# Two-layer modulated trunk with latent attention and convolution features

A Trainium2 kernel in Tile, and a series of changes to it. Each change is traced through the code, then its result is given.

For each layer the kernel runs `tokens`, which walks 18 token tiles in a software pipeline of named steps and writes split queries, keys and values to DRAM, then `features`, `attention` and `project`. Wide products are taken as three F32R matmuls over high and low parts that accumulate in one PSUM tile. In `attention` each job covers 512 queries of one head, and in layer 0 a head's last job also covers its 256 context queries: PE forms scores for pairs of key tiles in `sc`, ScalarE takes `Exp`, VectorE sums in `acc`, and PE accumulates values in `po`, with the negated row maximum entering as row 96 of `Q`. PSUM is shared by tags "a" to "e" with 3, 2, 1, 1 and 1 slots. Tile derives the waits between engines and the slot turns from the accesses in code order.

## The inputs

The reference program's inputs, by name, type and shape:

~~~text
x: float32 [1, 2048, 1024]
c: float32 [1, 1024]
ctx: float32 [1, 256, 1024]
c_ctx: float32 [1024]
norm_w: float32 [2, 1024]
w_mod: float32 [2, 1024, 3072]
b_mod: float32 [2, 3072]
w_in: float32 [2, 1024, 2720]
q_norm_w: float32 [2, 256]
w_uq: float32 [2, 256, 768]
kv_norm_w: float32 [2, 128]
w_ukv: float32 [2, 128, 1024]
q_head_norm_w: float32 [2, 96]
k_head_norm_w: float32 [2, 96]
sc_conv_w: float32 [2, 3, 256]
cf_conv_w: float32 [2, 31, 256]
cf_conv_b: float32 [2, 256]
cf_ln_w: float32 [2, 256]
cf_ln_b: float32 [2, 256]
cf_pw_w: float32 [2, 256, 256]
cf_pw_b: float32 [2, 256]
w_out: float32 [2, 1024, 1024]
~~~

## The kernel

This version passes the check below. Parts that the changes do not touch are left out, as marked.

~~~python
from contextlib import ExitStack, nullcontext
import numpy as np
import concourse.bass as bass
import concourse.tile as tile
from concourse import mybir
from concourse._compat import with_exitstack
F32 = mybir.dt.float32
F32R = mybir.dt.float32r
I32 = mybir.dt.int32
AF = mybir.ActivationFunctionType
ALU = mybir.AluOpType
AX = mybir.AxisListType
PSUM = bass.MemoryType.PSUM
DRAM = bass.MemoryType.DRAM
P = 128
D = 1024
KD = 8
SEQ = 2048
CTX = 256
NT = SEQ + CTX
NTT = NT // P
DEPTH = 2
H = 8
NOPE, ROPE, DV, QK = 64, 32, 64, 96
QR, KVR = 256, 128
TOK = QR + KVR + ROPE
EPS, LN_EPS = 1e-6, 1e-5
CK = 31
ZC = 15 + SEQ + 30 + CTX + 15
PC = 1 + SEQ + 2 + CTX + 1
V_NORM, V_BMOD, V_QN, V_KN, V_QH, V_KH, V_CB, V_LW, V_LB, V_PB, V_SC, V_CF = 0, 8, 32, 34, 35, 36, 37, 39, 41, 43, 45, 51
NV = 51 + 62
C_GA, C_SI, C_SB, C_SCC, C_GB, C_A, C_G, C_GC = 416, 928, 1184, 1440, 1696, 1952, 2208, 2464
FEAT = []
# ... lines 35 to 40 left out
WV = 1
PRI = {}
MY = 3
ZV = 255
MV = 0
MD = 2
NE = 2
AE = 8
WM = (0,0,0,1,2,2,2,2)
SPV = 7
ZF = 4
PS = (0,0)
PF = 0
FT = ','.split(',')
FW = 2
B = dict(sg=4, nqk=4, rawt=3, ch=2, cl=2, junk=2, vs=2, krt=2)
B1 = dict(B)
BL = (B, B1)
RR = 3
UV = 1
TAGS = dict(L="a", U0="a", V="a", U1="b", U2="b", K0="c", K1="e", Q0="e", Q1="c", T="a", s="d", U0e="d", Ve="d", K0e="d", U1e="b")
TAGS1 = dict(L="a", U0="a", V="a", U1="b", U2="b", K0="c", K1="d", Q0="e", Q1="d", T="e", s="a", U0e="b", Ve="e", U2e="d", U1e="c", Q0e="e", K1e="b", K0e="b", Q1e="c")
PM = 0
AV = 8
SEQP = "".split()
GA = 5
PO = 80
CE = 1
EE = 1
ME = 1
FM = 16
BES = (3.9, 1.9)
BEL = (6, 3)
AM = 14
STEPS = "K0 L R M0 T m m U0 M1 U1 U2 C0 K1 C1 C2 Q1 m m V S m Q0 m C3 m W m N1 q1 q0 N0 m m k1 r k0".split()
STEPS1 = "K1 L m m U0 R M0 m T r U1 C0 C1 Q0 U2 S m C2 K0 C3 N1 m m Q1 m q1 k0 m k1 q0 V m N0 W m".split()
@with_exitstack
def trunk(ctx: ExitStack, tc: tile.TileContext, ins, out):
    nc = tc.nc
    V, S, G, PE = nc.vector, nc.scalar, nc.gpsimd, nc.tensor
    def pool(stack, name, **kw):
        return stack.enter_context(tc.tile_pool(name=name, bufs=kw.pop("bufs", 1), **kw))
    cst = pool(ctx, "cst")
    ps = pool(ctx, "ps", space=PSUM)
    dr = pool(ctx, "dr", space=DRAM)
    def psum(tag, name):
        return ps.tile([P, 512], F32, tag=tag, name=name, bufs={"a": 3, "b": 2}.get(tag, 1))
    rinv = [cst.tile([P, NTT, H], F32, name=f"rinv{l}") for l in range(DEPTH)]
# ... lines 89 to 94 left out
    idr = cst.tile([P, P], F32R, name="idr")
# ... lines 96 to 99 left out
    onr = cst.tile([P, P], F32R, name="onr")
# ... lines 101 to 104 left out
    vec = cst.tile([P, DEPTH, NV], F32, name="vec")
    nc.sync.dma_start(vec, ins["vec"])
    cs = cst.tile([P, 16, ROPE], F32, name="cs")
    sn = cst.tile([P, 16, ROPE], F32, name="sn")
    wr = cst.tile([P, DEPTH, 4, ROPE], F32, name="wr")
    s4 = cst.tile([P, KD, 4], F32R, name="s4")
# ... lines 111 to 115 left out
    def tables():
        nc.sync.dma_start(wr, ins["wr"])
        nc.sync.dma_start(cs, ins["cs"])
        nc.sync.dma_start(sn, ins["sn"])
    rstd = cst.tile([P, NT], F32, name="rstd")
    mod = [cst.tile([P, 24, 2], F32, name=f"mod{l}") for l in range(DEPTH)]
    gain = [cst.tile([P, KD, 2], F32, name=f"gain{l}") for l in range(DEPTH)]
    rcol = rinv[1][:, :, 0:1]
    mx = [cst.tile([P, 4, 97], F32R, name=f"mx{i}") for i in range(2)]
# ... lines 125 to 129 left out
    kn_d = [dr.tile([H, NOPE, NTT, 2, P], F32, name=f"kn_d{l}") for l in range(DEPTH)]
    kr_d = [dr.tile([H, ROPE + 1, NTT, 2, P], F32, name=f"kr_d{l}") for l in range(DEPTH)]
    q_d = [dr.tile([H, QK, NTT, 2, P], F32, name=f"q_d{l}") for l in range(DEPTH)]
    v_d = [dr.tile([H, P, NTT, P], F32, name=f"v_d{l}") for l in range(DEPTH)]
    sga_d = [dr.tile([512, NT], F32, name=f"sga_d{l}") for l in range(DEPTH)]
    sgc_d = [dr.tile([256, NT], F32, name=f"sgc_d{l}") for l in range(DEPTH)]
    o_d = [dr.tile([H, P, NT], F32, name=f"o_d{l}") for l in range(DEPTH)]
    y_d = [dr.tile([512, NT], F32, name=f"y_d{l}") for l in range(DEPTH)]
    x1_d = dr.tile([D, NT], F32, name="x1_d")
    xs = [ins["xT"], x1_d]
    xg_d = dr.tile([D, NT], F32, name="xg_d")
# ... lines 141 to 152 left out
    def rsqrt_short(y, v, tmp):
        def root():
            V.reciprocal(tmp, v)
            S.activation(y, tmp, AF.Sqrt)
        return [
            root,
            lambda: V.tensor_tensor(tmp, y, y, op=ALU.mult),
            lambda: V.scalar_tensor_tensor(tmp, tmp, -0.5, v, op0=ALU.mult, op1=ALU.mult),
            lambda: V.scalar_tensor_tensor(y, tmp, 1.5, y, op0=ALU.add, op1=ALU.mult),
        ]
    def split(hi, lo, src, by=None):
        S.copy(hi, src)
        (by or G).tensor_tensor(lo, src, hi.bitcast(F32), op=ALU.subtract)
    def mm3(out_, ahi, alo, bhi, blo, first, last):
        PE.matmul(out_, lhsT=ahi, rhs=bhi, start=first, stop=False)
        PE.matmul(out_, lhsT=ahi, rhs=blo, start=False, stop=False)
        PE.matmul(out_, lhsT=alo, rhs=bhi, start=False, stop=last)
    def halves(l, j, ws, hi, lo, by=None):
        n = KD // len(ws)
        for i, w in enumerate(ws):
            nc.sync.dma_start(w, ins["w_mod"][l, i * n * P : (i + 1) * n * P, j * P : (j + 1) * P].rearrange("(k p) n -> p k n", p=P))
        for i, w in enumerate(ws):
            split(hi[:, i * n : (i + 1) * n], lo[:, i * n : (i + 1) * n], w, by)
        return hi, lo
    def modulation(l, js, parts, row, turn="a"):
        n = len(js)
        pm = psum("b", "pm")
        for i in range(n):
            ws = parts(i)
            for k in range(KD):
                for x in ws:
                    PE.matmul(pm[0:4, i * P : (i + 1) * P], lhsT=s4[:, k] if len(ws) == 2 else s4w[:, k], rhs=x[:, k], start=k == 0 and x is ws[0], stop=k == KD - 1 and x is ws[-1])
        V.tensor_copy(row, pm[0:4, 0 : n * P])
        pt = psum(turn, "pt")
        for i in range(n):
            PE.transpose(out=pt[:, 4 * i : 4 * i + 4], in_=row[:, i * P : (i + 1) * P], identity=idn[0:4, 0:4])
        out = mod[l][:, js[0] : js[0] + n, :]
        pt = pt[:, 0 : 4 * n].rearrange("p (j s) -> p j s", s=4)
        V.tensor_tensor(out, pt[:, :, 2:4], vec[:, l, V_BMOD + js[0] : V_BMOD + js[0] + n].unsqueeze(2).to_broadcast([P, n, 2]), op=ALU.add)
        V.tensor_tensor(out, pt[:, :, 0:2], out, op=ALU.add)
    def whole(j, w):
        w = w[0] if isinstance(w, list) else w
        nc.sync.dma_start(w, ins["w_mod"][0, :, j * P : (j + 1) * P].rearrange("(k p) n -> p k n", p=P))
        return (w,)
    def gains(l):
        V.scalar_tensor_tensor(gain[l], mod[l][:, 8:16, :], 1.0, vec[:, l, V_NORM : V_NORM + 8].unsqueeze(2).to_broadcast([P, KD, 2]), op0=ALU.add, op1=ALU.mult)
    def tokens(l, start):
        es = ExitStack()
        xp = pool(es, f"Tx{l}", reuse_waits="tile")
        wp = pool(es, f"Tw{l}", reuse_waits="tile")
        hp = pool(es, f"Th{l}", reuse_waits="tile")
        up = pool(es, f"Tu{l}", reuse_waits="tile")
        tp = pool(es, f"T{l}", reuse_waits="tile")
        wt_hi = wp.tile([P, KD, TOK], F32R, name="wt_hi")
        wt_lo = wp.tile([P, KD, TOK], F32R, name="wt_lo")
        sw = up.tile([P, 2, TOK], F32, name="sw")
        hw = up.tile([P, 1], F32, name="hw")
        def weights():
            rs = []
            for k in range(0, KD, 4):
                r = xp.tile([P, KD, 256], F32, tag="x", name="rw", bufs=XB).rearrange("p k t -> p (k t)")[:, : 4 * TOK].rearrange("p (k c) -> p k c", c=TOK)
                rs.append(r)
                for i in (0, 2):
                    nc.sync.dma_start(r[:, i : i + 2], ins["w_in"][l, (k + i) * P : (k + i + 2) * P, 0:TOK].rearrange("(k p) c -> p k c", p=P))
            for k in range(0, KD, 2):
                split(wt_hi[:, k : k + 2, :], wt_lo[:, k : k + 2, :], rs[k // 4][:, k % 4 : k % 4 + 2], V if WV else None)
        def weights2():
            r = hp.tile([P, KD, 256], F32, tag="hh", name="ru", bufs=2).rearrange("p k t -> p (k t)")[:, :1536].rearrange("p (k c) -> p k c", k=2)
            ru = hp.tile([P, KD, 256], F32, tag="hl", name="ru", bufs=2).rearrange("p k t -> p (k t)")[:, :1024].rearrange("p (h two d) -> p h two d", two=2, d=64)
            nc.sync.dma_start(r, ins["w_uq"][l].rearrange("(k p) c -> p k c", p=P))
            nc.sync.dma_start(ru, ins["w_ukv"][l].rearrange("p (h two d) -> p h two d", two=2, d=64))
            yield
            for lo, hi, raw, v in ((uk_lo, uk_hi, ru, V_KN), (uq_lo[:, 0], uq_hi[:, 0], r[:, 0], V_QN), (uq_lo[:, 1], uq_hi[:, 1], r[:, 1], V_QN + 1)):
                V.tensor_scalar(raw, raw, vec[:, l, v : v + 1], None, op0=ALU.mult)
                split(hi, lo, raw, V if UV else None)
            V.tensor_tensor(hw, vec[:, l, V_QH : V_QH + 1], vec[:, l, V_KH : V_KH + 1], op=ALU.mult)
            nc.sync.dma_start(kr_d[l][:, ROPE].rearrange("h n z t -> h (n z t)"), ins["one"])
            yield
            for j in range(4):
                V.tensor_tensor(tab[:, j], (cs, sn)[j % 2], wr[:, l, j, :].unsqueeze(1).to_broadcast([P, 16, ROPE]), op=ALU.mult)
        mods = [(0, j) for j in range(16, 24)] + [(1, j) for j in (*range(8, 16), *range(8))] if l == 0 else [(1, j) for j in range(16, 24)]
        landed = []
        def land():
            if mods:
                i, j = mods.pop(0)
                ws = [wp.tile([P, 4, P], F32, tag="wmod", name="wmod", bufs=3) for _ in range(2)]
                for z, w in enumerate(ws):
                    nc.sync.dma_start(w, ins["w_mod"][i, z * 512 : z * 512 + 512, j * P : (j + 1) * P].rearrange("(k p) n -> p k n", p=P))
                landed.append((i, j, ws))
        def chunk_mod():
            if not landed:
                return
            i, j, ws = landed.pop(0)
            pm = psum("d", "pm")
            for k in range(KD):
                PE.matmul(pm[:, 0:4], lhsT=ws[k // 4][:, k % 4], rhs=s4[:, k].bitcast(F32), start=k == 0, stop=k == KD - 1)
            to = mod[i][:, j, :]
            V.tensor_scalar(to, pm[:, 2:4], vec[:, i, V_BMOD + j : V_BMOD + j + 1], None, op0=ALU.add)
            V.tensor_tensor(to, pm[:, 0:2], to, op=ALU.add)
        tag = (TAGS, TAGS1)[l].get
        blocks = {}
        XB = 4 if l else 3
        def gained(b):
            s = b * 256
            j = 0 if s < SEQ else 1
            x = xp.tile([P, KD, 256], F32, tag="x", name="x", bufs=XB)
            nc.sync.dma_start(x, (xg_d if l else xs[0])[:, s : s + 256].rearrange("(k p) n -> p k n", p=P))
            yield
            if l:
                hh = hp.tile([P, KD, 256], F32R, tag="hh", name="hh", bufs=2)
                hl = hp.tile([P, KD, 256], F32R, tag="hl", name="hl", bufs=2)
                blocks[b] = (hh, hl, rcol[:, 2 * b : 2 * b + 2, 0])
                for k in range(0, KD, 2):
                    split(hh[:, k : k + 2], hl[:, k : k + 2], x[:, k : k + 2], V if b == 0 and k % 4 == 0 else None)
# ... lines 267 to 269 left out
            sq = xp.tile([P, KD, 256], F32, tag="sqx", name="sqx")
            hh = hp.tile([P, KD, 256], F32R, tag="hh", name="hh", bufs=2)
            hl = hp.tile([P, KD, 256], F32R, tag="hl", name="hl", bufs=2)
# ... lines 273 to 291 left out
            va = wp.tile([P, 2], F32, tag="va", name="va", bufs=2)
            V.tensor_scalar(va, pm[:, :2], 1.0 / D, EPS, op0=ALU.mult, op1=ALU.add)
            tm = wp.tile([P, 2], F32, tag="tm", name="tm", bufs=2)
            rx = wp.tile([P, 2], F32, tag="rx", name="rx", bufs=2)
# ... lines 296 to 301 left out
            for t in range(2):
                rep = tp.tile([P, P], F32, tag="rep", name="rep", bufs=2)
# ... lines 304 to 310 left out
        def shifts():
            sh = wp.tile([P, KD, 4], F32R, name="sh")
# ... lines 313 to 319 left out
            r = xp.tile([P, KD, 256], F32, tag="x", name="row", bufs=XB)
# ... lines 321 to 324 left out
            for j in range(2):
                pb = psum("b", "psb")
                PE.matmul(pb[:, :TOK], lhsT=sel[:, j], rhs=row, start=True, stop=True)
                S.copy(sw[:, j], pb[:, :TOK])
        def low(hh, hl, t, c0):
            pt = psum(tag("L"), "ptok")
            tt = slice(t * P, (t + 1) * P)
            for k in range(KD):
                mm3(pt[:, c0:TOK], hh[:, k, tt], hl[:, k, tt], wt_hi[:, k, c0:], wt_lo[:, k, c0:], k == 0, k == KD - 1)
            return pt
        class Tile128:
            def __init__(self, gt):
                self.gt = gt
                self.lat = gt < 16
                self.want_q = self.lat or l < DEPTH - 1
                self.ms = (1, 0) if self.want_q else (1,)
                self.g0 = 0 if self.want_q else 1
            def tag(self, k):
                tags = (TAGS, TAGS1)[l]
                return tags[k + "e"] if self.gt == NTT - 1 and k + "e" in tags else tags[k]
            def low(self):
                self.hh, self.hl, self.rx = blocks[self.gt // 2]
                self.c0 = 0 if self.want_q else QR
                self.pt = low(self.hh, self.hl, self.gt % 2, self.c0)
            def raws(self):
                c0, t, j = self.c0, self.gt % 2, 0 if self.lat else 1
                self.raw = tp.tile([P, TOK], F32, tag="rawt", name="rawt", bufs=BL[l]["rawt"])
                V.scalar_tensor_tensor(self.raw[:, c0:], self.pt[:, c0:TOK], self.rx[:, t : t + 1], sw[:, j, c0:], op0=ALU.mult, op1=ALU.add)
            def squares(self):
                self.ss = tp.tile([P, 3], F32, tag="ss", name="ss", bufs=2)
                for i, (a, e) in enumerate(((0, QR), (QR, QR + KVR), (QR + KVR, TOK))):
                    if a >= self.c0:
                        junk = tp.tile([P, QR], F32, tag="junkr", name="junkr")
                        S.activation(junk[:, : e - a], self.raw[:, a:e], AF.Square, accum_out=self.ss[:, i : i + 1])
            def turn(self):
                f0 = self.c0 // P
                px = psum(self.tag("T"), "px")
                for f in range(f0, 3):
                    PE.transpose(out=px[:, f * P : (f + 1) * P], in_=self.raw[:, f * P : (f + 1) * P], identity=idn)
                self.ch = tp.tile([P, 3, P], F32R, tag="ch", name="ch", bufs=BL[l]["ch"])
                self.cl = tp.tile([P, 3, P], F32R, tag="cl", name="cl", bufs=BL[l]["cl"])
                pxv = px[:, : 3 * P].rearrange("p (f t) -> p f t", t=P)
                S.copy(self.ch[:, f0:], pxv[:, f0:])
                V.tensor_tensor(self.cl[:, f0:], pxv[:, f0:], self.ch[:, f0:].bitcast(F32), op=ALU.subtract)
            def up_k(self):
                self.pk = psum(self.tag("U0"), "pk")
                mm3(self.pk, self.ch[:, 2], self.cl[:, 2], uk_hi[:, :, 0], uk_lo[:, :, 0], True, True)
                self.junk = {1: tp.tile([P, 768], F32, tag="junk", name="junk", bufs=BL[l]["junk"])}
                S.activation(self.junk[1][:, :512], self.pk, AF.Square)
            def up_q(self, e):
                if e == 0:
                    self.pq = []
                    self.junk[0] = tp.tile([P, 768], F32, tag="junk", name="junk", bufs=BL[l]["junk"])
                pq = psum(self.tag(f"U{e + 1}"), "pqh")
                for c in range(2):
                    mm3(pq[:, :384], self.ch[:, c], self.cl[:, c], uq_hi[:, c, e * 384 : (e + 1) * 384], uq_lo[:, c, e * 384 : (e + 1) * 384], c == 0, c == 1)
                S.activation(self.junk[0][:, e * 384 : (e + 1) * 384], pq[:, :384], AF.Square)
                self.pq.append(pq)
            def up_v(self):
                self.pv = psum(self.tag("V"), "pv")
                mm3(self.pv, self.ch[:, 2], self.cl[:, 2], uk_hi[:, :, 1], uk_lo[:, :, 1], True, True)
            def chain(self):
                ss = self.ss
                st = tp.tile([P, 2 * H + 1], F32, tag="st", name="st", bufs=2)
                sv = tp.tile([P, 2 * H + 1], F32, tag="sv", name="sv", bufs=2)
                wv = tp.tile([P, 4], F32, tag="wv", name="wv", bufs=2)
                tm = tp.tile([P, 2 * H + 1], F32, tag="tmh", name="tmh", bufs=2)
                self.hr = tp.tile([P, H], F32, tag="hr", name="hr", bufs=2)
# ... lines 393 to 413 left out
            def values(self):
                vs = tp.tile([P, H, P], F32R, tag="vs", name="vs", bufs=BL[l]["vs"])
                pvv = self.pv.rearrange("p (h d) -> p h d", d=64)
                S.activation(vs[:, :, 0:64], pvv, AF.Copy, scale=self.sv[:, 16:17])
                V.scalar_tensor_tensor(vs[:, :, 64:128], pvv, self.sv[:, 16:17], vs[:, :, 0:64].bitcast(F32), op0=ALU.mult, op1=ALU.subtract)
                nc.sync.dma_start(v_d[l][:, :, self.gt, :].rearrange("h p c -> p h c"), vs.bitcast(F32))
            def rotate_k(self):
                t1, t2 = (tab[:, 2, self.gt], tab[:, 3, self.gt]) if self.lat else (wr[:, l, 2], None)
                kr = self.raw[:, QR + KVR :]
                self.kt = tp.tile([P, 2, ROPE], F32, tag="krt", name="krt", bufs=BL[l]["krt"])
                G.tensor_tensor(self.kt[:, 0], kr, t1, op=ALU.mult)
                if t2 is not None:
                    for e in range(2):
                        G.tensor_tensor(self.kt[:, 1, 16 * e : 16 * e + 16], kr[:, 16 - 16 * e : 32 - 16 * e], t2[:, 16 * e : 16 * e + 16], op=ALU.mult)
                    G.tensor_tensor(self.kt[:, 0], self.kt[:, 0], self.kt[:, 1], op=ALU.add)
            def normed(self, m):
                if m == 1:
                    self.n = {}
                flat = self.n[m] = tp.tile([P, H * QK], F32, tag="nqk", name="nqk", bufs=BL[l]["nqk"])
# ... lines 433 to 440 left out
                tmp = tp.tile([P, H, ROPE], F32, tag="rtmp", name="rtmp", bufs=2) if self.lat else None
# ... lines 442 to 451 left out
            def out(self, m, e):
# ... lines 453 to 457 left out
                sg = tp.tile([P, 3, 2, P], F32R, tag="sg", name="sg", bufs=BL[l]["sg"])
# ... lines 459 to 478 left out
        def more(k):
            while k and ahead:
                try:
                    next(ahead[0])
                    k -= 1
                except StopIteration:
                    ahead.pop(0)
        def first(js, w, parts=None):
            for a in (0, 4):
                row = tp.tile([P, 768], F32, tag="junk", name="mrow", bufs=BL[l]["junk"])[0:4, : 4 * P]
                modulation(0, js[a : a + 4], lambda i: halves(0, js[a + i], w(a + i), *parts[(a + i) % len(parts)], V if ZV >> (a + i) & 1 else None) if parts and a + i >= ZF else whole(js[a + i], w(a + i)), row, "c")
        with start():
            if l == 0:
                pairs = [hp.tile([P, 2, KD, P], F32, tag=t, name="wm", bufs=2) for t in ("hh", "hh", "hl", "hl")]
# ... lines 493 to 498 left out
            if l == 0:
                pair = up.tile([P, 2, KD, P], F32, tag="tab", name="wm")
                spare = [[pair[:, 0]], [pair[:, 1]]]
                for t, n in (("uqh", 12), ("uql", 12), ("ukh", 8), ("ukl", 8)):
                    spare.append([up.tile([P, n, P], F32, tag=t, name="wm")[:, :KD]])
                for _ in range(2):
                    spare.append([tp.tile([P, 6, P], F32, tag="nqk", name="wm", bufs=BL[l]["nqk"])[:, :4] for _ in range(2)])
                parts = [[tp.tile([P, KD, P], F32R, tag=t, name="wm" + c, bufs=n) for c in "hl"] for t, n in (("sg", B["sg"]), ("sg", B["sg"]), ("vs", B["vs"]))]
                with tc.high_priority(offset=PF):
                    first(range(8), lambda i: spare[i], parts)
            uq_hi = up.tile([P, 2, 768], F32R, tag="uqh", name="uq_hi")
            uq_lo = up.tile([P, 2, 768], F32R, tag="uql", name="uq_lo")
            uk_hi = up.tile([P, H, 2, 64], F32R, tag="ukh", name="uk_hi")
            uk_lo = up.tile([P, H, 2, 64], F32R, tag="ukl", name="uk_lo")
            tab = up.tile([P, 4, 16, ROPE], F32, tag="tab", name="tab")
# ... lines 514 to 522 left out
        for _ in up_weights:
            pass
        nb = NT // 256
        tiles = {}
        mark = None
        land()
        for t in range(NTT + 2):
            if t == FM:
                mark = tc.cur_priority
            cur, mid, old = (tiles.get(i) if 0 <= i < NTT else None for i in (t, t - 1, t - 2))
            if t < NTT:
                if t % 2 == 0 and t // 2 not in blocks:
                    more(99)
                cur = tiles[t] = Tile128(t)
            rests = {}
            for step in (STEPS, STEPS1)[l]:
                kind, arg = step[0], int(step[1:] or 0)
                stack = ExitStack()
                if kind in PRI:
                    stack.enter_context(tc.high_priority(offset=PRI[kind]))
                if kind == "m":
                    more(1)
                elif kind == "M":
                    if arg == 0 or t < 8:
                        chunk_mod()
                        land()
                elif kind in cur_steps and cur:
                    getattr(cur, cur_steps[kind])()
                elif kind in "KQ" and old and (kind == "K" or old.want_q):
                    rests[kind.lower(), arg] = old.out(int(kind == "K"), arg)
                elif kind in "kq" and (kind, arg) in rests:
                    rests.pop((kind, arg))()
                elif kind in "UNVWC" and mid and (step not in ("U1", "U2", "N0") or mid.want_q):
                    if kind == "U":
                        mid.up_q(arg - 1) if arg else mid.up_k()
                    elif kind == "N":
                        mid.normed(arg)
                    elif kind == "V":
                        mid.up_v()
                    elif kind == "W":
# ... lines 563 to 572 left out
    def features(l, start):
        es = ExitStack()
        hp = pool(es, f"Fh{l}", reuse_waits="tile")
        wp = pool(es, f"Fw{l}", reuse_waits="tile")
        tp = pool(es, f"F{l}", reuse_waits="tile")
        x0 = pool(es, f"Fx{l}", reuse_waits="tile", side="right")
        xp = pool(es, f"Fo{l}", reuse_waits="tile", side="right")
        last = l == DEPTH - 1
        if last:
# ... lines 582 to 587 left out
        def prepare_h(gi, bi):
# ... lines 589 to 591 left out
            hh = where.tile([P, KD, n], F32R, tag="hh" + tag, name="hhf")
            hl = where.tile([P, KD, n], F32R, tag="hl" + tag, name="hlf")
            hs[gi, bi] = (hh, hl)
            for k in range(KD):
                x = x0.tile([P, 512], F32, tag="xk", name="xk", bufs=3) if gi == 0 else xp.tile([P, 512], F32, tag="xk", name="xk", bufs=2)
# ... lines 597 to 602 left out
        def prepare_w(i):
            if i >= nf * len(groups):
                return
            col = FEAT[i % nf][2]
            r = wp.tile([P, KD, P], F32, tag="wraw", name="wraw", bufs=2)
            nc.sync.dma_start(r, ins["w_in"][l, :, col : col + P].rearrange("(k p) n -> p k n", p=P))
            wh = wp.tile([P, KD, P], F32R, tag="wh", name="wh", bufs=2)
            wl = wp.tile([P, KD, P], F32R, tag="wl", name="wl", bufs=2)
            split(wh, wl, r, V if i < FW else None)
            ws[i] = (wh, wl)
# ... lines 613 to 620 left out
        z2 = tp.tile([P, 2, ZC], F32, name="z2")
        for a, e in ((0, 15), (15 + SEQ, 45 + SEQ), (45 + NT, ZC)):
            G.memset(z2[:, :, a:e], 0.0)
        halo = tp.tile([P, 2, 3], F32, name="halo")
        hv = tp.tile([P, NV], F32, name="hv")
        V.tensor_scalar(hv, vec[:, l], 0.5, None, op0=ALU.mult)
        pw_hi = tp.tile([P, 2, 256], F32R, name="pw_hi")
        pw_lo = tp.tile([P, 2, 256], F32R, name="pw_lo")
        def zcol(t):
            return t + (15 if t < SEQ else 45)
        def pointwise():
            for i in range(2):
                r = tp.tile([P, 256], F32, tag="ysc", name="pwraw", bufs=2)
                nc.sync.dma_start(r, ins["cf_pw_w"][l, i * P : (i + 1) * P, :])
                V.tensor_scalar(r, r, 0.25, None, op0=ALU.mult)
                split(pw_hi[:, i], pw_lo[:, i], r)
                yield 0.3
        def short_conv(i, s0, n, pr, bg):
# ... lines 639 to 653 left out
            for z in range(parts):
                b, f = (a + (e - a) * q // parts for q in (z, z + 1))
                y = tp.tile([P, 512], F32, tag="ysc", name="ysc", bufs=2)
# ... lines 657 to 663 left out
        def conv31(s, e):
# ... lines 665 to 677 left out
            cc = tp.tile([P, 2, 400], F32, tag="cc", name="cc", bufs=2)
# ... lines 679 to 681 left out
        WAIT = 4.0
        def normed(s, e, cc):
            n = e - s
            cost = n * 1.04e-3 + 0.07
            def total(x, name):
                hi = tp.tile([P, 2, 400], F32R, tag="zh", name="th")
                lo = tp.tile([P, 2, 400], F32R, tag="zl", name="tl")
                split(hi[:, :, :n], lo[:, :, :n], x[:, :, :n])
                yield WAIT
                pm = psum("e", name)
                for i in range(2):
                    for part in (hi, lo):
                        PE.matmul(pm[:, :n], lhsT=onr, rhs=part[:, i, :n], start=i == 0 and part is hi, stop=i == 1 and part is lo)
                return pm
# ... lines 696 to 700 left out
            sq = tp.tile([P, 2, 400], F32, tag="csq", name="csq")
# ... lines 702 to 704 left out
            va = tp.tile([P, 400], F32, tag="cva", name="cva")
            V.tensor_scalar(va[:, :n], pm[:, :n], 1.0 / 256, LN_EPS, op0=ALU.mult, op1=ALU.add)
            yield cost
            rs = tp.tile([P, 400], F32, tag="crs", name="crs")
# ... lines 709 to 711 left out
            zh = tp.tile([P, 2, 400], F32R, tag="zh", name="zh")
            zl = tp.tile([P, 2, 400], F32R, tag="zl", name="zl")
# ... lines 714 to 718 left out
            t = tp.tile([P, 2, 400], F32, tag="csq", name="csq")
# ... lines 720 to 727 left out
            for m in range(2):
                g = tp.tile([P, 400], F32, tag="sgcl", name="sgcl", bufs=2)
# ... lines 730 to 756 left out
        for gi, group in enumerate(groups):
# ... lines 758 to 761 left out
            def conv_tiles(i, s):
                key = "conv", i, s >= SEQ
                if key not in hold:
                    mine = [(a, n) for a, n in group if (a >= SEQ) == (s >= SEQ)]
                    n = sum(n for _, n in mine)
                    tag = "c" if s >= SEQ else ""
                    w = 260 if s >= SEQ else 772
                    pr = tp.tile([P, w], F32, tag="pr" + tag, name="pr", bufs=1 if tag else 2)
                    bg = tp.tile([P, w], F32, tag="bg" + tag, name="bg", bufs=1 if tag else 2)
                    hold[key] = (pr, bg, mine[0][0], n)
                return hold[key]
            def unit(f, bi):
# ... lines 774 to 781 left out
                if kind in ("g", "gb", "gc", "ga"):
                    t = wp.tile([P, 512], F32, tag="tg", name="tg", bufs=5)
# ... lines 784 to 795 left out
                elif kind == "sc":
                    t = wp.tile([P, 512], F32, tag="tg", name="tg", bufs=5)
# ... lines 798 to 842 left out
            if nextb in tasks:
                for _ in nextb:
                    pass
                tasks.remove(nextb)
        if not AM:
            mark = tc.cur_priority
        beside(1e9)
        es.close()
        return mark
    def attention(l, start):
        es = ExitStack()
        tp = pool(es, f"A{l}", reuse_waits="tile")
        vp = pool(es, f"Av{l}", reuse_waits="tile")
        op = pool(es, f"Ao{l}", reuse_waits="tile", side="right")
        hp = [pool(es, f"Aa{l}", reuse_waits="tile", side="right"), pool(es, f"Ab{l}", reuse_waits="tile")]
        last = l == DEPTH - 1
        jobs = []
        for h in range(H):
            for s in range(0, SEQ, 512):
                jobs.append([(h, s, 512, 0)])
            if not last:
                jobs[-1].append((h, SEQ, 256, 16))
        scale = QK ** -0.5
        kv = {}
        count = [0]
        def load(h):
            K = hp[h % 2].tile([97, NTT, 2, P], F32R, tag="K", name="K")
            G.dma_start(K[0:NOPE], kn_d[l][h])
            G.dma_start(K[NOPE:97], kr_d[l][h])
            Q = hp[h % 2].tile([97, NTT, 2, P], F32R, tag="Q", name="Q")
            nq_ = (SEQ if last else NT) // P
            G.dma_start(Q[0:QK, :nq_], q_d[l][h, :, :nq_])
            Vt = vp.tile([P, NTT, P], F32R, tag=f"V{h % 2}", name="Vt")
            G.dma_start(Vt, v_d[l][h])
            kv[h] = (K, Vt, Q)
        def prepare(h, s, n, k0):
            K, Vt, Q = kv[h]
            keys = [(a, min(512, NT - a)) for a in range(k0 * P, NT, 512)]
            m = mx[count[0] % 2]
            early = count[0] < NE
            count[0] += 1
            part = m
            nq = n // P
            steps = []
            def chunk(t, c, a, w):
                pm = psum("b", "pmax")
                PE.matmul(pm[:, :w], lhsT=Q[0:QK, s // P + t, 0], rhs=K[0:QK, a // P : (a + w) // P, 0], start=True, stop=True)
                V.tensor_reduce(part[:, t, c : c + 1], pm[:, :w], axis=AX.X, op=ALU.max)
            def finish():
                V.tensor_reduce(m[:, 0:nq, 96:97], part[:, 0:nq, 0 : len(keys)], axis=AX.X, op=ALU.max, negate=True)
            def turn():
                px = psum("b" if early else "e", "pmt")
                for t in range(nq):
                    PE.matmul(px[0:97, t * P : (t + 1) * P], lhsT=m[:, t, :], rhs=idr, start=True, stop=True)
                S.copy(Q[96:97, s // P : (s + n) // P, 0], px[96:97, :n].rearrange("p (a t) -> p a t", t=P))
            for t in range(nq):
                for c, (a, w) in enumerate(keys):
                    steps.append(lambda t=t, c=c, a=a, w=w: chunk(t, c, a, w))
            return steps, finish, turn
        LEAD = 3
        queue = []
        sums = [0]
        def ahead(idx, share):
            while len(sums) <= idx + 1 and len(sums) <= len(jobs):
                steps, ends = [], []
                for j in jobs[len(sums) - 1]:
                    a, finish, turn = prepare(*j)
                    steps += [[st] for st in a]
                    steps[-1].append(finish)
                    ends.append(turn)
                steps[-1] += ends
                queue.extend(steps)
                sums.append(sums[-1] + len(steps))
            if idx < len(jobs):
                goal = sums[idx] + round(share * (sums[idx + 1] - sums[idx]))
                while sums[-1] - len(queue) < goal:
                    with tc.high_priority(offset=PO):
                        for st in queue.pop(0):
                            st()
        with start():
            load(0)
            ahead(0, 1)
        late = []
        def flush():
            for st in late:
                st()
            late.clear()
        for idx, job in enumerate(jobs):
            h = job[0][0]
            if job[0][1] == (1024 if h else 512) and h + 1 < H:
                load(h + 1)
            pairs = [(j, it) for j in job for it in range(j[3], NTT, 2)]
            for pi, ((h, s, n, k0), kt0) in enumerate(pairs):
                if idx == len(jobs) - 1 and pi == len(pairs) - AE:
                    mark = tc.cur_priority
                K, Vt, Q = kv[h]
                first, final = kt0 == k0, kt0 == NTT - 2
                if first:
                    po = psum("c", "po")
                    acc = psum("d", "acc")
                p = tp.tile([P, 2, 512], F32, tag="p", name="p", bufs=4)
                ph = tp.tile([P, 2, 512], F32R, tag="ph", name="ph", bufs=3)
                pl = tp.tile([P, 2, 512], F32R, tag="pl", name="pl", bufs=3)
                scs = []
                for z in range(2):
                    kt, qt = kt0 + z, slice(s // P, (s + n) // P)
                    sc = psum("a", "sc")
                    PE.matmul(sc[:, :n], lhsT=K[0:97, kt, 0], rhs=Q[0:97, qt, 0], start=True, stop=False)
                    PE.matmul(sc[:, :n], lhsT=K[0:QK, kt, 0], rhs=Q[0:QK, qt, 1], start=False, stop=False)
                    PE.matmul(sc[:, :n], lhsT=K[0:QK, kt, 1], rhs=Q[0:QK, qt, 0], start=False, stop=True)
                    S.activation(p[:, z, :n], sc[:, :n], AF.Exp, scale=scale)
                    S.activation(ph[:, z, :n], sc[:, :n], AF.Exp, scale=scale)
                G.tensor_tensor(pl[:, :, :n], p[:, :, :n], ph[:, :, :n].bitcast(F32), op=ALU.subtract)
                flush()
                for z in range(2):
                    if first and z == 0:
                        V.tensor_copy(acc[:, :n], p[:, 0, :n])
                    else:
                        V.tensor_tensor(acc[:, :n], acc[:, :n], p[:, z, :n], op=ALU.add)
                for z in range(2):
                    at = pi + (z + 1) / 2 + LEAD
                    if at <= len(pairs):
                        ahead(idx + 1, at / len(pairs))
                    else:
                        ahead(idx + 1, 1)
                        ahead(idx + 2, (at - len(pairs)) / len(pairs))
                def products(kt0=kt0, n=n, Vt=Vt, ph=ph, pl=pl, po=po, first=first, final=final):
                    for z in range(2):
                        PE.matmul(po[:, :n], lhsT=Vt[:, kt0 + z, :], rhs=ph[:, z, :n], start=first and z == 0, stop=False)
                        PE.matmul(po[:, :n], lhsT=Vt[:, kt0 + z, :], rhs=pl[:, z, :n], start=False, stop=final and z == 1)
                def close(h=h, s=s, n=n, po=po, acc=acc):
                    accs = op.tile([P, 512], F32, tag="o", name="accs", bufs=3)
                    S.activation(accs[:, :n], acc[:, :n], AF.Copy, scale=2.0)
                    o = op.tile([P, 512], F32, tag="o", name="o", bufs=3)
                    S.copy(o[:, :n], po[:, :n])
                    nc.sync.dma_start(o_d[l][h, :, s : s + n], o[:, :n])
                    nq = n // P
                    px = psum("e", "psum_t")
                    for t in range(nq):
                        PE.transpose(out=px[:, t * P : (t + 1) * P], in_=accs[:, t * P : (t + 1) * P], identity=idn)
                    sm = tp.tile([P, 4], F32, tag="sm", name="sm", bufs=2)
                    V.tensor_reduce(sm[:, :nq], px[:, :n].rearrange("p (t k) -> p t k", k=P), axis=AX.X, op=ALU.add)
                    V.reciprocal(rinv[l][:, s // P : s // P + nq, h], sm[:, :nq])
                late.append(products)
                if final:
                    late.append(close)
        if not AE:
            mark = tc.cur_priority
        flush()
        if not last:
            gains(l + 1)
        es.close()
        return mark
    def project(l, start):
        es = ExitStack()
        last = l == DEPTH - 1
        bp = pool(es, f"Ob{l}", reuse_waits="tile")
        op = pool(es, f"Oo{l}", reuse_waits="tile", side="right")
        rp = pool(es, f"Or{l}", reuse_waits="tile", side="right")
        ap = pool(es, f"Oa{l}", reuse_waits="tile", side="right")
        wps = [pool(es, f"Ow{l}{i}", reuse_waits="tile", side="right") for i in range(3)]
        wo = {}
        def prepare_w(m):
            r = rp.tile([P, KD, P], F32, tag="wraw", name="wraw")
            nc.sync.dma_start(r, ins["w_out"][l, :, m * P : (m + 1) * P].rearrange("(k p) n -> p k n", p=P))
            where = wps[WM[m]]
            wo[m] = (where.tile([P, KD, P], F32R, tag=f"woh{m}", name="woh"), where.tile([P, KD, P], F32R, tag=f"wol{m}", name="wol"))
            split(*wo[m], r, V if m < 4 and SPV & 1 or m >= 4 and SPV & 2 else None)
# ... lines 1011 to 1015 left out
        def prepare_y(bi):
            s, n = blocks[bi]
            where = (ap, bp)[bi % 2]
            yh = where.tile([P, KD, 512], F32R, tag="yh", name="yh")[:, :, :n]
            yl = where.tile([P, KD, 512], F32R, tag="yl", name="yl")[:, :, :n]
            ys[bi] = (yh, yl)
            for k in order:
                r = rp.tile([P, 512], F32, tag="yr", name="yr", bufs=4)
                if k >= 4:
                    nc.sync.dma_start(r[:, :n], y_d[l][(k - 4) * P : (k - 3) * P, s : s + n])
                else:
                    lo = rp.tile([P, 512], F32, tag="ylo", name="ylo", bufs=2)
                    g = rp.tile([P, 512], F32, tag="yg", name="yg", bufs=2)
# ... lines 1029 to 1033 left out
                    for t in range(n // P):
                        rr = rp.tile([P, 2, 64], F32, tag="rr", name="rr", bufs=RR)
# ... lines 1036 to 1050 left out
        for bi, (s, n) in enumerate(blocks):
# ... lines 1052 to 1054 left out
            acc = None if last else rp.tile([P, 512], F32, tag="acc", name="acc")
            for i, m in enumerate(range(KD) if ahead else order):
# ... lines 1057 to 1060 left out
                x = op.tile([P, 512], F32, tag="xo", name="xo", bufs=3)
# ... lines 1062 to 1069 left out
                xg = rp.tile([P, 512], F32, tag="xg" if i % 2 else "wraw", name="xg")
# ... lines 1071 to 1078 left out
            if not last:
# ... lines 1080 to 1084 left out
                va = op.tile([P, 4], F32, tag="va", name="va")
                tm = op.tile([P, 4], F32, tag="tm", name="tm")
# ... lines 1087 to 1090 left out
                for t in range(nt):
                    rep = op.tile([P, P], F32, tag="rep", name="rep", bufs=2)
# ... lines 1093 to 1097 left out
    def since(mark):
        if mark is None:
            return nullcontext
        return lambda: tc.high_priority(offset=tc.cur_priority - mark)
# ... lines 1102 to 1110 left out
def _axial_tables():
    rows = SEQ // 64
    pos_r = np.repeat(np.arange(rows, dtype=np.float32), 64)
    pos_c = np.tile(np.arange(64, dtype=np.float32), rows)
    nf = ROPE // 4
    inv = (np.float32(10000.0) ** (-np.arange(nf, dtype=np.float32) / np.float32(nf))).astype(np.float32)
    ang = np.concatenate([pos_r[:, None] * inv, pos_c[:, None] * inv], axis=-1).astype(np.float32)
    return np.cos(ang).astype(np.float32), np.sin(ang).astype(np.float32)
def _columns(v):
    return v.reshape(DEPTH, -1, P).transpose(2, 0, 1)
def kernel(**inputs):
# ... lines 1122 to 1132 left out
    arrays["vec"] = np.ascontiguousarray(np.concatenate([
# ... lines 1134 to 1136 left out
        taps(a["sc_conv_w"]), taps(a["cf_conv_w"])], axis=2))
    wq, wk = a["q_head_norm_w"][:, NOPE:], a["k_head_norm_w"][:, NOPE:]
    swap = lambda w: np.concatenate([w[:, 16:], w[:, :16]], axis=1)
    wr = np.stack([wq, swap(wq), wk, swap(wk)], axis=1)
    arrays["wr"] = np.ascontiguousarray(np.broadcast_to(wr[None], (P, DEPTH, 4, ROPE)))
    cos, sin = _axial_tables()
    arrays["cs"] = np.ascontiguousarray(np.concatenate([cos, cos], 1).reshape(16, P, ROPE).transpose(1, 0, 2))
    arrays["sn"] = np.ascontiguousarray(np.concatenate([-sin, sin], 1).reshape(16, P, ROPE).transpose(1, 0, 2))
    arrays["idn"] = np.eye(P, dtype=f)
    arrays["one"] = np.ones((H, 2 * NT), f)
    nc = bacc.Bacc("TRN2", target_bir_lowering=False, num_devices=1)
    ins = {}
    for n, v in arrays.items():
        ins[n] = nc.dram_tensor(f"in_{n}", v.shape, mybir.dt.from_np(v.dtype), kind="ExternalInput").ap()
    out = nc.dram_tensor("out_xT", (D, SEQ), F32, kind="ExternalOutput").ap()
    with tile.TileContext(nc, schedule_with_timeline_sim=True) as tc:
        trunk(tc, ins, out)
    r = run_bass_kernel_spmd(nc, [{f"in_{n}": v for n, v in arrays.items()}], core_ids=[0])
    return np.ascontiguousarray(r.results[0]["out_xT"].T).reshape(1, SEQ, D)
~~~

## The check

Each version is built for the chip and then run in the instruction-level simulator with its race detector on. The run must end, and the outputs must be finite and agree with the reference within bounds. A version can fail by a data race (a PSUM bank conflict among them), a semaphore race, a deadlock, NaN or inf, wrong values, a read of memory that it has not written, or a refusal by the build. The simulator fills memory that was never written with NaN and refuses most reads of bytes that still belong to an earlier tile. Tile gives a tile its slot at its first write; tiles of one tag take their slots in the order in which the code first writes them, while other ready work may be reordered; a deadlock over slots is found when the kernel is built.

## Change 1, to the kernel above

~~~diff
--- before.py
+++ after.py
@@ -525,7 +525,6 @@
         nb = NT // 256
         tiles = {}
         mark = None
-        land()
         for t in range(NTT + 2):
             if t == FM:
                 mark = tc.cur_priority
@@ -855,6 +854,7 @@
         vp = pool(es, f"Av{l}", reuse_waits="tile")
         op = pool(es, f"Ao{l}", reuse_waits="tile", side="right")
         hp = [pool(es, f"Aa{l}", reuse_waits="tile", side="right"), pool(es, f"Ab{l}", reuse_waits="tile")]
+        mp = pool(es, f"Am{l}", reuse_waits="tile") if l < DEPTH - 1 else None
         last = l == DEPTH - 1
         jobs = []
         for h in range(H):
@@ -949,7 +949,8 @@
                     sc = psum("a", "sc")
                     PE.matmul(sc[:, :n], lhsT=K[0:97, kt, 0], rhs=Q[0:97, qt, 0], start=True, stop=False)
                     PE.matmul(sc[:, :n], lhsT=K[0:QK, kt, 0], rhs=Q[0:QK, qt, 1], start=False, stop=False)
-                    PE.matmul(sc[:, :n], lhsT=K[0:QK, kt, 1], rhs=Q[0:QK, qt, 0], start=False, stop=True)
+                    for r in range(3):
+                        PE.matmul(sc[:, :n], lhsT=K[32 * r : 32 * r + 32, kt, 1], rhs=Q[32 * r : 32 * r + 32, qt, 0], start=False, stop=r == 2, tile_position=(32 * r, 0))
                     S.activation(p[:, z, :n], sc[:, :n], AF.Exp, scale=scale)
                     S.activation(ph[:, z, :n], sc[:, :n], AF.Exp, scale=scale)
                 G.tensor_tensor(pl[:, :, :n], p[:, :, :n], ph[:, :, :n].bitcast(F32), op=ALU.subtract)
~~~

The change drops the `land()` call ahead of the loop in `tokens`, opens an unused pool `mp` in `attention`, and splits the third score matmul into three 32-row matmuls with a `tile_position`. Two things are to be checked: whether the three row tiles never write the one PSUM bank of `sc` at the same time, and whether the remaining `M` steps still fill every `mod` column before its first read.

The loop `for r in range(3)` issues three matmuls into `sc[:, :n]` with `tile_position` (0, 0), (32, 0) and (64, 0). Each writes 128 partitions and n = 512 columns (256 for the context queries), so all three write one whole bank or half of it. They stand next to each other on PE, write one tile from one engine, and no line puts a wait between them; only queue order relates them. Queue order fixes the sequence of starts and ends, yet matmuls on different row groups start about 4 ns apart and overlap. The Trainium skill's page "PSUM — Partial Sum Buffer" leaves it to software to keep two row tiles off one bank and quadrant. The pieces r = 0 and r = 1 therefore write the bank of `sc` concurrently.

For l = 0, `mods` holds 8 + 16 = 24 columns. `M0` runs on 20 trips and `M1` on 8, so 28 steps call `chunk_mod()`. The first finds `landed` empty, and the 25th, at t = 16, fills the last column. For l = 1, 8 columns meet 20 steps. The columns are complete; the row tiles race.

Verdict: it fails with a data race.

Result: the version failed with a data race.

~~~text
PsumBankConflict: PSUM bank conflict (core 0): PE WRITE(sc_8698) and the earlier PE WRITE(sc_8698) both use PSUM bank 6, partitions 0-31, and nothing orders them: the earlier instruction is PE instruction #4222 and engine PE is only synchronized with PE instructions through #4211. PSUM collision: two Tensor Engine matmuls from different row tiles (stationary operands at SBUF partitions 0 and 32, tiling mode 32x128) write the same PSUM bank quadrant (partitions 0-127 and 0-127) without ordering. The PE array runs different row tiles of one tiling mode concurrently; on trn2 this is NRT error 1004 (PSUM_COLLISION) at 4 or more fp32 columns per matmul and silently wrong sums at 1-2 columns. Order the two with a semaphore wait, or put them on different banks. (neuron-cc's scheduler fences such pairs, in a pass concourse does not run; Tile serializes the accesses to each PSUM bank.)
[cut]
~~~

## Change 2, to the kernel above

~~~diff
--- before.py
+++ after.py
@@ -72,8 +72,8 @@
 BES = (3.9, 1.9)
 BEL = (6, 3)
 AM = 14
-STEPS = "K0 L R M0 T m m U0 M1 U1 U2 C0 K1 C1 C2 Q1 m m V S m Q0 m C3 m W m N1 q1 q0 N0 m m k1 r k0".split()
-STEPS1 = "K1 L m m U0 R M0 m T r U1 C0 C1 Q0 U2 S m C2 K0 C3 N1 m m Q1 m q1 k0 m k1 q0 V m N0 W m".split()
+STEPS = "K0 L R T m m U0 U1 U2 C0 K1 C1 C2 Q1 m m V S m Q0 m C3 m W m N1 q1 q0 N0 m m k1 r k0".split()
+STEPS1 = "K1 L m m U0 R m T r U1 C0 C1 Q0 U2 S m C2 K0 C3 N1 m m Q1 m q1 k0 m k1 q0 V m N0 W m".split()
 @with_exitstack
 def trunk(ctx: ExitStack, tc: tile.TileContext, ins, out):
     nc = tc.nc
@@ -230,25 +230,6 @@
             yield
             for j in range(4):
                 V.tensor_tensor(tab[:, j], (cs, sn)[j % 2], wr[:, l, j, :].unsqueeze(1).to_broadcast([P, 16, ROPE]), op=ALU.mult)
-        mods = [(0, j) for j in range(16, 24)] + [(1, j) for j in (*range(8, 16), *range(8))] if l == 0 else [(1, j) for j in range(16, 24)]
-        landed = []
-        def land():
-            if mods:
-                i, j = mods.pop(0)
-                ws = [wp.tile([P, 4, P], F32, tag="wmod", name="wmod", bufs=3) for _ in range(2)]
-                for z, w in enumerate(ws):
-                    nc.sync.dma_start(w, ins["w_mod"][i, z * 512 : z * 512 + 512, j * P : (j + 1) * P].rearrange("(k p) n -> p k n", p=P))
-                landed.append((i, j, ws))
-        def chunk_mod():
-            if not landed:
-                return
-            i, j, ws = landed.pop(0)
-            pm = psum("d", "pm")
-            for k in range(KD):
-                PE.matmul(pm[:, 0:4], lhsT=ws[k // 4][:, k % 4], rhs=s4[:, k].bitcast(F32), start=k == 0, stop=k == KD - 1)
-            to = mod[i][:, j, :]
-            V.tensor_scalar(to, pm[:, 2:4], vec[:, i, V_BMOD + j : V_BMOD + j + 1], None, op0=ALU.add)
-            V.tensor_tensor(to, pm[:, 0:2], to, op=ALU.add)
         tag = (TAGS, TAGS1)[l].get
         blocks = {}
         XB = 4 if l else 3
@@ -525,7 +506,6 @@
         nb = NT // 256
         tiles = {}
         mark = None
-        land()
         for t in range(NTT + 2):
             if t == FM:
                 mark = tc.cur_priority
@@ -542,10 +522,6 @@
                     stack.enter_context(tc.high_priority(offset=PRI[kind]))
                 if kind == "m":
                     more(1)
-                elif kind == "M":
-                    if arg == 0 or t < 8:
-                        chunk_mod()
-                        land()
                 elif kind in cur_steps and cur:
                     getattr(cur, cur_steps[kind])()
                 elif kind in "KQ" and old and (kind == "K" or old.want_q):
@@ -855,6 +831,7 @@
         vp = pool(es, f"Av{l}", reuse_waits="tile")
         op = pool(es, f"Ao{l}", reuse_waits="tile", side="right")
         hp = [pool(es, f"Aa{l}", reuse_waits="tile", side="right"), pool(es, f"Ab{l}", reuse_waits="tile")]
+        mp = pool(es, f"Am{l}", reuse_waits="tile") if l < DEPTH - 1 else None
         last = l == DEPTH - 1
         jobs = []
         for h in range(H):
@@ -862,6 +839,7 @@
                 jobs.append([(h, s, 512, 0)])
             if not last:
                 jobs[-1].append((h, SEQ, 256, 16))
+        mods = [] if last else [(l, j) for j in range(16, 24)] + [(l + 1, j) for j in (*range(8, 16), *range(8), *range(16, 24))]
         scale = QK ** -0.5
         kv = {}
         count = [0]
@@ -922,6 +900,17 @@
         with start():
             load(0)
             ahead(0, 1)
+        ready = []
+        def split_mods():
+            for _ in range(min(len(mods), 2 if idx < MD else 1)):
+                i, j = mods.pop(0)
+                w = mp.tile([P, KD, P], F32, tag="wm", name="wm", bufs=2)
+                hi, lo = (mp.tile([P, KD, P], F32R, tag="wm" + c, name="wm" + c, bufs=2) for c in "hl")
+                ready.append((i, j, halves(i, j, [w], hi, lo, V if MV else None)))
+        def use_mods():
+            while ready:
+                i, j, parts = ready.pop(0)
+                modulation(i, (j,), lambda _: parts, mp.tile([4, P], F32, tag="mrow", name="mrow", bufs=2))
         late = []
         def flush():
             for st in late:
@@ -966,6 +955,10 @@
                     else:
                         ahead(idx + 1, 1)
                         ahead(idx + 2, (at - len(pairs)) / len(pairs))
+                if pi == len(pairs) // 2:
+                    split_mods()
+                if pi == len(pairs) - ME:
+                    use_mods()
                 def products(kt0=kt0, n=n, Vt=Vt, ph=ph, pl=pl, po=po, first=first, final=final):
                     for z in range(2):
                         PE.matmul(po[:, :n], lhsT=Vt[:, kt0 + z, :], rhs=ph[:, z, :n], start=first and z == 0, stop=False)
@@ -990,6 +983,7 @@
             mark = tc.cur_priority
         flush()
         if not last:
+            assert not mods and not ready
             gains(l + 1)
         es.close()
         return mark
~~~

The change moves the later modulation columns out of `tokens` and computes them in `attention`, through `split_mods`, `use_mods` and a new pool `mp`. Two things are to be checked: whether the jobs drain all of `mods` and `ready` before `gains` and `project` read `mod`, and whether the `pm` and `pt` tiles get their turns on PSUM tags "b" and "a" without a deadlock.

For l = 0, `mods` lists 8 + 24 = 32 columns, and 8 heads times 4 query blocks give 32 jobs. A job has 9 pairs, or 10 with its context part. `split_mods()` runs at pair 4 or 5 and pops two columns for `idx` 0 and 1 (`MD = 2`), then one: 4 + 28 = 32, reached at `idx` 29. `use_mods()` runs at the last pair (`ME = 1`) and empties `ready`. `gains(l + 1)` and `project` come after the loop in code, so every column is written before it is read.

On tag "b", `pm` shares 2 slots with `pmax`, whose reader is `V.tensor_reduce`, and with the first two `pmt` tiles (`NE = 2`), which `S.copy` reads; `pm` needs only `s4` and the `wmh` and `wml` tiles, two slots each for at most two columns per job, and `V.tensor_copy` into `mrow` releases it. On tag "a", `pt` follows `sc` tiles that two `Exp` activations release. Those need `p`, four slots, whose readers stand in its own pair, and `ph`, three slots, whose tile from three pairs back has its `products` flushed two pairs back. Each wait points to earlier code, so no circle closes.

Verdict: it passes the check.

Result: the version passed the check.

## Change 3, to the kernel above

~~~diff
--- before.py
+++ after.py
@@ -949,7 +949,8 @@
                     sc = psum("a", "sc")
                     PE.matmul(sc[:, :n], lhsT=K[0:97, kt, 0], rhs=Q[0:97, qt, 0], start=True, stop=False)
                     PE.matmul(sc[:, :n], lhsT=K[0:QK, kt, 0], rhs=Q[0:QK, qt, 1], start=False, stop=False)
-                    PE.matmul(sc[:, :n], lhsT=K[0:QK, kt, 1], rhs=Q[0:QK, qt, 0], start=False, stop=True)
+                    for r in range(3):
+                        PE.matmul(sc[:, :n], lhsT=K[32 * r : 32 * r + 32, kt, 1], rhs=Q[32 * r : 32 * r + 32, qt, 0], start=False, stop=r == 2, tile_position=(32 * r, 0))
                     S.activation(p[:, z, :n], sc[:, :n], AF.Exp, scale=scale)
                     S.activation(ph[:, z, :n], sc[:, :n], AF.Exp, scale=scale)
                 G.tensor_tensor(pl[:, :, :n], p[:, :, :n], ph[:, :, :n].bitcast(F32), op=ALU.subtract)
~~~

The change replaces the 96-row matmul of the low half of `K` with three 32-row matmuls placed by `tile_position` and accumulating into `sc`. Two things are to be checked: whether the three row tiles never write the one PSUM bank of `sc` at the same time, and whether their slices cover rows 0 to 95 once each at positions that match their start partitions.

After two matmuls of 97 and 96 rows, the loop `for r in range(3)` sends three matmuls to PE back to back, all with output `sc[:, :n]`. With n = 512 and 4 bytes per element that is 2 KiB per partition, one full bank, on all 128 partitions. Their stationary operands start at partitions 0, 32 and 64, so they sit on three row tiles of one 32-row tiling. Nothing separates them: they share an engine and a tile, and no semaphore wait is printed between them. PE keeps matmuls in order by start and end, but those on different row groups run at the same time, about 4 ns apart. The Trainium skill, "PSUM — Partial Sum Buffer", states that two row tiles writing one bank and quadrant collide unless software separates them. The write of r = 1 meets that of r = 0 in `sc`, at the first score of the first pair.

The slices `32 * r : 32 * r + 32` give rows 0–31, 32–63 and 64–95, which is `QK` = 96 once each, and `(32 * r, 0)` equals each start partition. The coverage is right; the concurrent writes are the fault.

Verdict: it fails with a data race.

Result: the version failed with a data race.

~~~text
PsumBankConflict: PSUM bank conflict (core 0): PE WRITE(sc_8695) and the earlier PE WRITE(sc_8695) both use PSUM bank 6, partitions 0-31, and nothing orders them: the earlier instruction is PE instruction #4222 and engine PE is only synchronized with PE instructions through #4210. PSUM collision: two Tensor Engine matmuls from different row tiles (stationary operands at SBUF partitions 0 and 32, tiling mode 32x128) write the same PSUM bank quadrant (partitions 0-127 and 0-127) without ordering. The PE array runs different row tiles of one tiling mode concurrently; on trn2 this is NRT error 1004 (PSUM_COLLISION) at 4 or more fp32 columns per matmul and silently wrong sums at 1-2 columns. Order the two with a semaphore wait, or put them on different banks. (neuron-cc's scheduler fences such pairs, in a pass concourse does not run; Tile serializes the accesses to each PSUM bank.)
[cut]
~~~

## Change 4, on top of change 2

~~~diff
--- before.py
+++ after.py
@@ -938,7 +938,8 @@
                     sc = psum("a", "sc")
                     PE.matmul(sc[:, :n], lhsT=K[0:97, kt, 0], rhs=Q[0:97, qt, 0], start=True, stop=False)
                     PE.matmul(sc[:, :n], lhsT=K[0:QK, kt, 0], rhs=Q[0:QK, qt, 1], start=False, stop=False)
-                    PE.matmul(sc[:, :n], lhsT=K[0:QK, kt, 1], rhs=Q[0:QK, qt, 0], start=False, stop=True)
+                    for r in range(3):
+                        PE.matmul(sc[:, :n], lhsT=K[32 * r : 32 * r + 32, kt, 1], rhs=Q[32 * r : 32 * r + 32, qt, 0], start=False, stop=r == 2, tile_position=(32 * r, 0))
                     S.activation(p[:, z, :n], sc[:, :n], AF.Exp, scale=scale)
                     S.activation(ph[:, z, :n], sc[:, :n], AF.Exp, scale=scale)
                 G.tensor_tensor(pl[:, :, :n], p[:, :, :n], ph[:, :, :n].bitcast(F32), op=ALU.subtract)
~~~

The change divides the last of the three score matmuls into three matmuls over 32 partitions each, with `tile_position` set to each slice's start. Two things are to be checked: whether the pieces add to the sum that the two earlier matmuls left in `sc`, with `stop` only on the last, and whether matmuls on different row tiles are kept from accessing that PSUM bank together.

The matmul of `K[0:97, kt, 0]` has `start=True` and writes every column of `sc[:, :n]` on 128 partitions; the next one adds with `start=False`. The three new pieces also carry `start=False`, take rows 0–31, 32–63 and 64–95 of the low half of `K` against the same rows of `Q`, and set `stop` only at r = 2. Together they are the 96-row product, so as a sum the group is complete.

Each piece is placed at `(32 * r, 0)`, so the three lie on row tiles 0, 32 and 64, and each writes n = 512 columns (256 for context) of the same bank and the same four quadrants. No instruction or wait stands between them; their only order is PE's queue. That order does not keep the first out of the bank while the second writes, because matmuls on different row groups overlap with starts about 4 ns apart. The Trainium skill's "PSUM — Partial Sum Buffer" page names this pair as a collision that software must prevent. Pieces r = 0 and r = 1 write `sc` together with nothing separating them, which is a race.

Verdict: it fails with a data race.

Result: the version failed with a data race.

~~~text
PsumBankConflict: PSUM bank conflict (core 0): PE WRITE(sc_8338) and the earlier PE WRITE(sc_8338) both use PSUM bank 6, partitions 0-31, and nothing orders them: the earlier instruction is PE instruction #4030 and engine PE is only synchronized with PE instructions through #4019. PSUM collision: two Tensor Engine matmuls from different row tiles (stationary operands at SBUF partitions 0 and 32, tiling mode 32x128) write the same PSUM bank quadrant (partitions 0-127 and 0-127) without ordering. The PE array runs different row tiles of one tiling mode concurrently; on trn2 this is NRT error 1004 (PSUM_COLLISION) at 4 or more fp32 columns per matmul and silently wrong sums at 1-2 columns. Order the two with a semaphore wait, or put them on different banks. (neuron-cc's scheduler fences such pairs, in a pass concourse does not run; Tile serializes the accesses to each PSUM bank.)
[cut]
~~~
